# A change to a kernel

A Trainium2 kernel in raw Bass for eight cores. Each change is traced through the code before it is run; then its result is given, and at the end why.

## The inputs

From the reference program:

~~~python
D_MODEL = 1024
BATCH = 1
SEQ = 2048
DEPTH = 1
CHUNK = 64
HEAD_DIM = 64
ROPE_THETA = 10000.0
EPS = 1e-6
NEG_INF = -1e30
SWA_Q_HEADS = 8
SWA_KV_HEADS = 2
SWA_GROUP = SWA_Q_HEADS // SWA_KV_HEADS
SWA_WINDOW = 128
SWA_WINDOW_CHUNKS = SWA_WINDOW // CHUNK
SWA_Q_W = SWA_Q_HEADS * HEAD_DIM
SWA_KV_W = SWA_KV_HEADS * HEAD_DIM
SGU_GROUPS = 4
SGU_GROUP_WIDTH = 64
SGU_WIDTH = SGU_GROUPS * SGU_GROUP_WIDTH
SGU_BLOCK = 128
MEM_LEN = 256
MEM_HEADS = 4
MEM_WIDTH = MEM_HEADS * HEAD_DIM
N_BRANCHES = 3
D_FF = 4 * D_MODEL
IN_COLS = SWA_Q_W + 2 * SWA_KV_W + 2 * SGU_WIDTH + MEM_WIDTH
MIX_WIDTH = SWA_Q_W + SGU_WIDTH + MEM_WIDTH
IN_SPLITS = (SWA_Q_W, SWA_Q_W + SWA_KV_W, SWA_Q_W + 2 * SWA_KV_W,
             SWA_Q_W + 2 * SWA_KV_W + 2 * SGU_WIDTH)
kernel_name = 'hybrid_chunk_causal_gated_block'
_drawn_inputs = setup_inputs
def setup_inputs(seed: int = 0) -> dict:
    key = jax.random.key(seed)
    ks = jax.random.split(key, 24)
    f32 = jnp.float32
    nrm = lambda k, shp, scale: jax.random.normal(k, shp, f32) * scale
    gain = lambda k, shp: 1.0 + 0.02 * jax.random.normal(k, shp, f32)
    x = jax.random.normal(ks[0], (BATCH, SEQ, D_MODEL), f32)
    mem = jax.random.normal(ks[1], (BATCH, MEM_LEN, D_MODEL), f32)
    offset = jax.random.randint(ks[2], (BATCH,), 0, 65536, dtype=jnp.int32)
    positions = (offset[:, None] + jnp.arange(SEQ, dtype=jnp.int32)[None, :]).astype(jnp.int32)
    w_branch = jnp.concatenate([
        nrm(ks[13], (DEPTH, SWA_Q_W, D_MODEL), SWA_Q_W ** -0.5),
        nrm(ks[14], (DEPTH, SGU_WIDTH, D_MODEL), SGU_WIDTH ** -0.5),
        nrm(ks[15], (DEPTH, MEM_WIDTH, D_MODEL), MEM_WIDTH ** -0.5)], axis=1)
    return {
        'x': x,
        'mem': mem,
        'positions': positions,
        'attn_norm_g': gain(ks[3], (DEPTH, D_MODEL)),
        'w_in': nrm(ks[4], (DEPTH, D_MODEL, IN_COLS), D_MODEL ** -0.5),
        'swa_sinks': nrm(ks[5], (DEPTH, SWA_Q_HEADS), 1.0),
        'sgu_ln_g': gain(ks[6], (DEPTH, SGU_WIDTH)),
        'sgu_ln_b': nrm(ks[7], (DEPTH, SGU_WIDTH), 0.02),
        'sgu_w_s': nrm(ks[8], (DEPTH, SGU_GROUPS, SGU_BLOCK, SGU_BLOCK), SGU_BLOCK ** -0.5),
        'sgu_b_s': 1.0 + nrm(ks[9], (DEPTH, SGU_GROUPS, SGU_BLOCK), 0.1),
        'mem_norm_g': gain(ks[10], (DEPTH, D_MODEL)),
        'w_mem_kv': nrm(ks[11], (DEPTH, D_MODEL, 2 * MEM_WIDTH), D_MODEL ** -0.5),
        'w_gate': nrm(ks[12], (DEPTH, D_MODEL, N_BRANCHES * D_MODEL), D_MODEL ** -0.5),
        'b_gate': nrm(ks[16], (DEPTH, N_BRANCHES * D_MODEL), 0.02),
        'w_branch': w_branch,
        'w_out': nrm(ks[17], (DEPTH, D_MODEL, D_MODEL), D_MODEL ** -0.5),
        'ffn_norm_g': gain(ks[18], (DEPTH, D_MODEL)),
        'w_ff1': nrm(ks[19], (DEPTH, D_MODEL, D_FF), D_MODEL ** -0.5),
        'w_ff2': nrm(ks[20], (DEPTH, D_FF, D_MODEL), D_FF ** -0.5),
        'final_norm_g': gain(ks[21], (D_MODEL,)),
    }
def setup_inputs(seed=0):
    import zlib
    import numpy as np
    out = dict(_drawn_inputs(seed))
    spreads = {}
    factors = {'attn_norm_g': 4.737,
     'swa_sinks': 64.0,
     'sgu_ln_g': 22.508,
     'sgu_ln_b': 21.743,
     'mem_norm_g': 8.0,
     'b_gate': 8.0,
     'ffn_norm_g': 12.668,
     'final_norm_g': 7.593,
     'sgu_b_s': 3.725}
    for name, (base, spread) in spreads.items():
        noise = np.random.default_rng([zlib.crc32(name.encode()), seed]).standard_normal(out[name].shape)
        drawn = base * np.exp(spread * noise) if base else spread * noise
        out[name] = __import__('jax').numpy.asarray(drawn.astype(out[name].dtype))
    for name, factor in factors.items():
        out[name] = (out[name] * factor).astype(out[name].dtype)
    return out
~~~

## The kernel

This version passes the check below. Parts that the changes do not touch are left out, as marked.

~~~python
import concourse.bass as bass
from concourse import mybir
from contextlib import ExitStack
F32 = mybir.dt.float32
F32R = mybir.dt.float32r
I32 = mybir.dt.int32
ACT = mybir.ActivationFunctionType
ALU = mybir.AluOpType
AX = mybir.AxisListType
CORES = 8
P = 128
D = 1024
KC = D // P
SEQ = 2048
T = SEQ // CORES
CH = 64
HALO = CH
TH = HALO + T
NCH = T // CH
NT = T // P
MEM = 256
MT = MEM // P
EPS = 1e-6
SCALE = CH ** -0.5
GELU_C, GELU_S = 0.044715, 0.7978845608028654
MASKED = -1e31
WINDOWS = (0, HALO, TH - P)
FIRST, TOGETHER = 4, 4
PAIR = 2 * TH + 2 * TOGETHER * P
ATTEND = 0
Q_S, V_S, U_S, Z_S, QM_S = 4, 5, 6, 8, 10
PROJ, MEM_STRIPS, GATES, BRANCH, OUT, QUARTERS = 12, 4, 24, 8, 8, 4
# ... lines 33 to 37 left out
STRIPS = FF0 + QUARTERS * 2 * KC
HALVED = FIRST
RAW_SLOTS, W_SLOTS = 4, 4
WARM = 8
LO_AHEAD = W_SLOTS - 1
C_GATTN, C_GMEM, C_GFFN, C_GFIN = 0, 8, 16, 24
C_BGATE = 32
C_SINK = 56
C_INVF, C_SIGN, C_HALFPI, C_MASK = 60, 61, 62, 63
GAINS = 64
C_BS = GAINS
C_LNG = C_BS + 2 * P
C_LNB = C_LNG + 256
C_WS = C_LNB + 256
C_ALL = C_WS + 4 * P
ST_MAX, ST_NEGM, ST_SINKEXP, ST_SUM, ST_RDEN = 0, 4, 8, 12, 16
ST_BN, ST_LN, ST_LNRSTD = 20, 32, 36
ST_MS, ST_RSTD, ST_MEM_MS, ST_MEM_RSTD, ST_Y_MS, ST_Y_RSTD = 40, 44, 48, 50, 52, 54
ST_X1_SUM, ST_R2, ST_Y_SUM = 56, 58, 60
ST_QSCALE = 48 + 16
TWO_PI_PARTS = (6.28125, 0.00193023681640625, 5.062669515609741e-06, 7.6936233e-09)
ROUND = 12582912.0
def build(nc, xw, memT, early, weights, small, gfin, yT):
    ctx = ExitStack()
    with ctx:
        def sb(name, shape, dt=F32):
            return ctx.enter_context(nc.sbuf_tensor(name, shape, dt))
        def sem(name):
            return ctx.enter_context(nc.semaphore(name))
# ... lines 67 to 69 left out
        RAW = [sb(f"RAW{j}", [P, D]) for j in range(RAW_SLOTS)]
        W_hi = [sb(f"W_hi{j}", [P, D], F32R) for j in range(W_SLOTS)]
        W_lo = [sb(f"W_lo{j}", [P, D], F32R) for j in range(W_SLOTS)]
        XW = sb("XW", [P, GAINS + FIRST * PAIR])
        mem_x = sb("mem_x", [P, KC * MEM])
        G = sb("G", [P, GATES * T])
        C = sb("C", [P, C_ALL - GAINS])
        HB = sb("HB", [P, GATES])
        EARLY = sb("EARLY", [P, TH + P], I32)
# ... lines 79 to 85 left out
        KM, VM = sb("KM", [P, 2 * MEM]), sb("VM", [P, MT * 256])
        v_tok = sb("v_tok", [P, NCH * P])
        probsT, ff_rows = sb("probsT", [P, 1024]), sb("ff_rows", [P, 4 * T])
        st = sb("st", [P, 66])
        neg_sink = sb("neg_sink", [P, 4])
        mh, one = sb("mh", [P, 1]), sb("one", [P, 1])
        PS = ctx.enter_context(nc.psum_tensor("PS", [P, 8 * 512], F32))
        def bank(i, n=512, o=0):
            return PS[:, 512 * i + o:512 * i + o + n]
# ... lines 95 to 106 left out
        x2 = G[:, KC * T:2 * KC * T].rearrange("p (t c) -> p t c", t=NT)
        x1_tok = G[:, 2 * KC * T:3 * KC * T].rearrange("p (t c) -> p t c", t=NT)
        gain_row = mem_x[:, 0:D]
# ... lines 110 to 117 left out
        y_stored = [sem(f"y_stored{j}") for j in range(4)]
        gain_loaded = sem("gain_loaded")
        early_loaded, rest_loaded = (sem(n) for n in ("early_loaded", "rest_loaded"))
        names = """half_hi half_lo w_hi w_lo strip_done act_evicted dve_evicted setup hb_ready power_set warm_set
            x_hi h_ready x_squared x_sum x_stat x_ms x_rstd x_rows_ready x_spread x_rstd_ready
            mem_hi mem_ready mem_squared mem_sum mem_stat mem_ms mem_rstd mem_rows_ready mem_spread mem_rstd_ready
            angle_step angle trig rope_scaled q_scaled k_swapped k_step k_ready q_swapped q_step q_ready
            v_turned v_copied z_step z_y_ready z_tanh z_ready
            ln_stat ln_var ln_step ln_rstd ln_x ln_gx ln_ready sgu_mixed sgu_bias sgu_o sgu_hi sgu_ready
            scored masked row_max neg_max shifted exp_done den_done rden_done p_ready turned probsT_copied pv_done o_hi o_ready
            gate_ready term_ready merged_sum merged_hi merged_ready
            x1_ready hf_hi hf_ready x1_turned x1_copied x1_sum x1_ms r2_ready
            ff1_evicted hid_hi hid_sq hid_ready first_done x2_ready x2_sum x2_sums x2g_ready
            x2_ms y_rstd y_ready""".split()
        sig = {n: sem(n) for n in names}
        def place(h):
            return 2 * (h % 2) + h // 2
        def acc(half, t):
            return bank(4 + 2 * half + t)
        ff1_strip = lambda q, j: FF0 + q * 2 * KC + j
        ff2_strip = lambda q, m: FF0 + q * 2 * KC + KC + m
        hidden = lambda q: (M_hi, M_lo) if q % 2 == 0 else (O_hi, O_lo)
        def dve_evictions(s):
            return s - V_S + 1 - (MEM0 - QM_S if s >= MEM0 else 0)
        program = ctx.enter_context(nc.Block())
        @program.sync
        def _(sp):
            def load(s):
                if s >= FIRST + RAW_SLOTS:
                    sp.wait_ge(sig["w_lo"], s - RAW_SLOTS - FIRST + 1)
                sp.dma_start(RAW[s % RAW_SLOTS][:], weights[s - FIRST, :, :]).then_inc(raw_loaded[s % RAW_SLOTS], 16)
            half = KC * MEM // 2
            for j in range(FIRST):
                part = slice(GAINS + j * PAIR if j else 0, GAINS + (j + 1) * PAIR)
                sp.dma_start(XW[:, part], xw[:, part]).then_inc(first_loaded[j], 16)
            load(4)
            load(5)
            sp.dma_start(EARLY[:], early[:, :]).then_inc(early_loaded, 16)
            for s in range(6, 8):
                load(s)
            for j in range(2):
                part = slice(j * half, (j + 1) * half)
                sp.dma_start(mem_x[:, part], memT[:, part]).then_inc(mem_loaded[j], 16)
                load(8 + j)
            sp.dma_start(C[:], small[:, :]).then_inc(rest_loaded, 16)
            for s in range(10, FF0 + 4):
                load(s)
            sp.wait_ge(sig["turned"], NCH + NT)
            sp.dma_start(gain_row, gfin[0:1, :].partition_broadcast(P).squeeze(1)).then_inc(gain_loaded, 16)
            for s in range(FF0 + 4, STRIPS):
                load(s)
            for j in range(4):
                half, t = j % 2, j // 2
                sp.wait_ge(sig["y_ready"], j + 1)
                sp.dma_start(yT[:, 512 * j:512 * (j + 1)], x2[:, t, 512 * half:512 * (half + 1)]).then_inc(y_stored[j], 16)
            for j in range(4):
                sp.wait_ge(y_stored[j], 16)
        @program.tensor
        def _(pe):
            def product(s, k, out, hi, lo, start, stop, shared=False):
                w = slice(k * P, (k + 1) * P)
                wh, wl = W_hi[s % W_SLOTS][:, w], W_lo[s % W_SLOTS][:, w]
                pe.matmul(out, wh, hi, start=start, stop=False, skip_group_check=shared)
                pe.matmul(out, wh, lo, start=False, stop=False, skip_group_check=shared)
                return pe.matmul(out, wl, hi, start=False, stop=stop, skip_group_check=shared)
            def strip(s, out, src, pitch, first, width):
                pe.wait_ge(sig["w_lo"], s - HALVED + 1)
                for k in range(KC):
                    t = slice(k * pitch + first, k * pitch + first + width)
                    last = product(s, k, out, src[0][:, t], src[1][:, t], k == 0, k == KC - 1)
                last.then_inc(sig["strip_done"], 1)
            def bank_free(s):
                if s <= U_S:
                    pe.wait_ge(sig["act_evicted"], {V_S: 2, U_S: 1}[s])
                    return
                last = s - 4 if s - 2 in (Z_S, Z_S + 1, MEM0, MEM0 + 1) else s - 2
                if QM_S <= last < MEM0:
                    pe.wait_ge(sig["act_evicted"], last - QM_S + 6)
                else:
                    pe.wait_ge(sig["dve_evicted"], dve_evictions(last))
            def by_token(s, half, out, src, pitch, first, ready=None):
                pe.wait_ge(sig["w_lo"], s - HALVED + 1)
                for i in range(KC // 2):
# ... lines 201 to 213 left out
            def turn(out, in_):
                return pe.transpose(out, in_, ident)
            def spread(rows, out, starts, name):
                for j, t in enumerate(starts):
                    last = turn(out[:, t:t + P], rows[:, j * P:(j + 1) * P])
                last.then_inc(name, 1)
            def token_stat(src, out, starts, name):
                for j, t in enumerate(starts):
                    last = pe.matmul(out[:, j:j + 1], src[:, t:t + P], one[:], start=True, stop=True)
                last.then_inc(name, 1)
            H, O, M = (H_hi, H_lo), (O_hi, O_lo), (M_hi, M_lo)
# ... lines 225 to 238 left out
            def proj(s):
                if s >= V_S:
                    bank_free(s)
                at, width = (0, TH) if s == V_S else (HALO, T)
                strip(s, bank(4 if s == Q_S else s % 2, width), H, TH, at, width)
# ... lines 244 to 289 left out
            def swa_turn(n):
                pe.wait_ge(sig["p_ready"], (n + 1))
                for c in range(4):
                    last = turn(bank(4)[:, c * P:(c + 1) * P], probs[n % 2][:, c * P:(c + 1) * P])
                last.then_inc(sig["turned"], 1)
            def swa_pv(n):
                pe.wait_ge(sig["probsT_copied"], n + 1)
                if n == 0:
                    pe.wait_ge(sig["v_copied"], 1)
                pe.wait_ge(sig["o_ready"], n)
                for kv in range(2):
                    last = pe.matmul(bank(7)[CH * kv:CH * kv + CH, 0:256], v_tok[:, n * P + CH * kv:n * P + CH * kv + CH],
                                     probsT[:, 256 * kv:256 * kv + 256], start=True, stop=True)
                last.then_inc(sig["pv_done"], 1)
# ... lines 304 to 322 left out
            def mem_turn(t):
                pe.wait_ge(sig["p_ready"], (NCH + t + 1))
                for j in range(4 * MT):
                    last = turn(PS[:, 2048 + j * P:2048 + (j + 1) * P], probs[t % 2][:, j * P:(j + 1) * P])
                last.then_inc(sig["turned"], 1)
# ... lines 328 to 376 left out
            def strip_pair(s, outs, src, ready, late):
                for first, end in ((0, KC - late), (KC - late, KC)):
                    for j in range(2):
# ... lines 380 to 386 left out
                        if end == KC:
                            last.then_inc(sig["strip_done"], 1)
            pe.wait_ge(sig["dve_evicted"], dve_evictions(GATE0 + GATES - 1))
            strip_pair(OUT0, (bank(0, T), bank(1, T)), M, sig["merged_ready"], 2)
# ... lines 391 to 393 left out
            def ff1_bank(i):
                return bank((i + 2) % 3, T)
            def ff1(q):
                for j in range(KC):
                    i = q * KC + j
                    if i == 0:
                        pe.wait_ge(sig["x1_ready"], OUT - 1)
                        strip_pair(FF0, (ff1_bank(0), ff1_bank(1)), H, sig["hf_ready"], 1)
                    elif i >= 2:
                        if i == 2:
                            pe.wait_ge(sig["x1_ready"], OUT)
                        else:
                            pe.wait_ge(sig["ff1_evicted"], i - 2)
                        strip(ff1_strip(q, j), ff1_bank(i), H, T, 0, T)
                    if i == 3:
                        turn_x1()
            def turn_x1():
                for half in range(2):
                    for t in range(NT):
                        for j in range(4):
                            at = (4 * half + j) * T + t * P
                            last = turn(acc(half, t)[:, j * P:(j + 1) * P], x1[:, at:at + P])
                        last.then_inc(sig["x1_turned"], 1)
            def ff2(q):
                hi, lo = hidden(q)
                if q == 0:
                    pe.wait_ge(sig["x1_copied"], 4)
                for m in range(KC):
                    s, half, pair = ff2_strip(q, m), m // 4, m % 4
                    wh, wl = W_hi[s % W_SLOTS], W_lo[s % W_SLOTS]
                    pe.wait_ge(sig["w_lo"], s - HALVED + 1)
                    for t in range(NT):
                        for i in range(2):
                            k = 2 * pair + i
                            if half == 0 and t == 0:
                                pe.wait_ge(sig["hid_ready"], q * KC + k + 1)
                            tokens, cols = slice(k * T + t * P, k * T + (t + 1) * P), slice(512 * i, 512 * (i + 1))
                            begin, end = q == 0 and k == 0, q == QUARTERS - 1 and k == KC - 1
                            pe.matmul(acc(half, t), hi[:, tokens], wh[:, cols], start=begin, stop=False)
                            pe.matmul(acc(half, t), hi[:, tokens], wl[:, cols], start=False, stop=False)
                            last = pe.matmul(acc(half, t), lo[:, tokens], wh[:, cols], start=False, stop=end)
                        if t == 0 and q == QUARTERS - 1 and pair == 3:
                            last.then_inc(sig["first_done"], 1)
                    last.then_inc(sig["strip_done"], 1)
            for q in range(QUARTERS):
                ff1(q)
                ff2(q)
        @program.scalar
        def _(act):
            def split_hi(s):
                if s >= STRIPS:
                    return
                act.wait_ge(raw_loaded[s % RAW_SLOTS], 16 * (s // RAW_SLOTS))
                act.wait_ge(sig["strip_done"], s - W_SLOTS + 1)
                act.activation(W_hi[s % W_SLOTS][:], RAW[s % RAW_SLOTS][:], ACT.Copy).then_inc(sig["w_hi"], 1)
            def mean_square(src, c, n, name):
                act.activation(st[:, c:c + n], src, ACT.Copy, scale=1.0 / D, bias=EPS).then_inc(name, 1)
            def mem_hi(k):
                t = slice(k * MEM, (k + 1) * MEM)
                if k % 4 == 0:
                    act.wait_ge(mem_loaded[k // 4], 16)
                act.activation(M_hi[:, t], mem_x[:, t], ACT.Copy, scale=col(C_GMEM + k)).then_inc(sig["mem_hi"], 1)
            def x_hi(k):
                t = slice(k * TH, (k + 1) * TH)
                if k % 2 == 0:
                    act.wait_ge(first_loaded[k // 2], 16)
                act.activation(H_hi[:, t], x_at(k), ACT.Copy, scale=col(C_GATTN + k)).then_inc(sig["x_hi"], 1)
            def half_hi(k):
                j, part = k // 2, slice(k % 2 * TOGETHER * P, (k % 2 + 1) * TOGETHER * P)
                act.activation(W_hi[j][:, part], first_w(j)[:, part], ACT.Copy).then_inc(sig["half_hi"], 1)
            def evict(i):
                s = FIRST - 1 if i < TOGETHER else Q_S + i - TOGETHER
                act.wait_ge(sig["strip_done"], s + 1)
                dst = q_raw[:, i - 1, :] if i else k_raw[:]
                act.activation(dst, bank(i, T if i else TH), ACT.Copy).then_inc(sig["act_evicted"], 1)
            def evict_qm(j):
                act.wait_ge(sig["strip_done"], QM_S + j + 1)
                act.activation(qm[:, j * T:(j + 1) * T], bank((QM_S + j) % 2, T), ACT.Copy).then_inc(sig["act_evicted"], 1)
            def x_squares(j):
                t = slice(2 * j * TH, 2 * (j + 1) * TH)
                act.activation(x_sq[:, t], pairs[:, j, 0:2 * TH], ACT.Square).then_inc(sig["x_squared"], 1)
            def mem_squares(j):
                t = slice(2 * j * MEM, 2 * (j + 1) * MEM)
                if j % 2 == 0:
                    act.wait_ge(mem_loaded[j // 2], 16)
                act.activation(mem_sq[:, t], mem_x[:, t], ACT.Square).then_inc(sig["mem_squared"], 1)
# ... lines 480 to 532 left out
            def gelu_tanh():
                act.wait_ge(sig["z_y_ready"], 1)
                act.activation(z_y[:], z_y[:], ACT.Tanh, scale=GELU_S).then_inc(sig["z_tanh"], 1)
            def gate_slot(g):
                split_hi(GATE0 + g + W_SLOTS)
                act.wait_ge(sig["dve_evicted"], dve_evictions(GATE0 + g))
                act.activation(G3[:, g, :], gate_in[g % 2], ACT.Tanh, bias=HB[:, g:g + 1], scale=0.5)\
                    .then_inc(sig["gate_ready"], 1)
            def swa_exps(n):
                act.wait_ge(sig["neg_max"], n + 1)
                for c in range(4):
                    act.activation(probs[n % 2][:, c * P:(c + 1) * P], scores[:, c, 0:P], ACT.Exp, scale=SCALE,
                                   bias=st[:, ST_NEGM + c:ST_NEGM + c + 1],
                                   accum_out=st[:, ST_SUM + c:ST_SUM + c + 1]).then_inc(sig["exp_done"], 1)
                act.wait_ge(sig["shifted"], n + 1)
                act.activation(st[:, ST_SINKEXP:ST_SINKEXP + 4], st[:, ST_SINKEXP:ST_SINKEXP + 4], ACT.Exp)\
                    .then_inc(sig["exp_done"], 1)
            def mem_exps(t):
                act.wait_ge(sig["neg_max"], NCH + t + 1)
                for c in range(4):
                    act.activation(probs[t % 2][:, c * MEM:(c + 1) * MEM], scores[:, c, :], ACT.Exp,
                                   scale=st[:, ST_QSCALE + t:ST_QSCALE + t + 1],
                                   bias=st[:, ST_NEGM + c:ST_NEGM + c + 1],
                                   accum_out=st[:, ST_SUM + c:ST_SUM + c + 1]).then_inc(sig["exp_done"], 1)
            def turned_copy(i, width):
                act.wait_ge(sig["turned"], i + 1)
                act.activation(probsT[:, 0:width], PS[:, 2048:2048 + width], ACT.Copy).then_inc(sig["probsT_copied"], 1)
            def head_major(tile, k0, n, t0, width):
                return tile[:].rearrange("p (k t) -> p k t", t=T)[:, k0:k0 + n, t0:t0 + width]
            def swa_o(n):
                act.wait_ge(sig["pv_done"], n + 1)
                act.activation(head_major(O_hi, 0, 4, n * CH, CH), bank(7, 256).rearrange("p (s c) -> p s c", c=CH),
                               ACT.Copy).then_inc(sig["o_hi"], 1)
            def mem_o(t):
                act.wait_ge(sig["pv_done"], NCH + t + 1)
                act.activation(head_major(O_hi, 6, 2, t * P, P), bank(7, 256).rearrange("p (s c) -> p s c", c=P),
                               ACT.Copy).then_inc(sig["o_hi"], 1)
            def sgu_o():
                act.wait_ge(sig["sgu_o"], 1)
                act.activation(O_hi[:, 4 * T:6 * T].rearrange("p (j t) -> p j t", t=T), mixed, ACT.Copy).then_inc(sig["sgu_hi"], 1)
            def square_x2(half):
                for t in range(NT):
                    i, c = 2 * half + t, ST_Y_SUM + 2 * t + half
                    act.wait_ge(sig["x2_ready"], i + 1)
                    if half == 0:
                        act.wait_ge(sig["x1_sum"], NT)
                    else:
                        act.wait_ge(sig["x2_sum"], i - 1)
                    act.activation(ff_rows[:, 512 * t:512 * (t + 1)], x2[:, t, 512 * half:512 * (half + 1)], ACT.Square,
                                   accum_out=st[:, c:c + 1]).then_inc(sig["x2_sum"], 1)
            for g in range(GATES):
                if g == ATTEND:
                    swa_exps(0)
                gate_slot(g)
                for n in range(NCH):
                    if g == 3 * n + 2 + ATTEND:
# ... lines 589 to 608 left out
            for m in range(OUT):
                t = slice(m * T, (m + 1) * T)
                act.wait_ge(sig["x1_ready"], m + 1)
                act.activation(H_hi[:, t], x1[:, t], ACT.Copy, scale=col(C_GFFN + m)).then_inc(sig["hf_hi"], 1)
                split_hi(OUT0 + m + W_SLOTS)
            def ff1(q):
                hi = hidden(q)[0]
                for j in range(KC):
                    i = q * KC + j
                    act.wait_ge(sig["strip_done"], ff1_strip(q, j) + 1)
                    if i >= 2:
                        act.wait_ge(sig["hid_sq"], i - 1)
                    act.activation(relu[i % 2], bank((i + 2) % 3, T), ACT.Relu).then_inc(sig["ff1_evicted"], 1)
                    act.wait_ge(sig["ff1_evicted"], i + 1)
                    act.activation(hi[:, j * T:(j + 1) * T], relu[i % 2], ACT.Square).then_inc(sig["hid_hi"], 1)
                    split_hi(ff1_strip(q, j) + W_SLOTS)
                    if i in (4, 5):
                        for t in range(NT):
                            half = i - 4
                            act.wait_ge(sig["x1_turned"], 2 * half + t + 1)
                            act.activation(x1_tok[:, t, 512 * half:512 * (half + 1)], acc(half, t), ACT.Copy)\
                                .then_inc(sig["x1_copied"], 1)
                    if i in (6, 7):
                        t = i - 6
                        act.wait_ge(sig["x1_copied"], 4)
                        if t == 1:
                            act.wait_ge(sig["x1_sum"], 1)
                        act.activation(ff_rows[:], x1_tok[:, t, :], ACT.Square,
                                       accum_out=st[:, ST_X1_SUM + t:ST_X1_SUM + t + 1]).then_inc(sig["x1_sum"], 1)
            for q in range(QUARTERS):
                ff1(q)
                for m in range(KC):
                    split_hi(ff2_strip(q, m) + W_SLOTS)
                    if q == QUARTERS - 1 and m == 5:
                        square_x2(0)
            square_x2(1)
        @program.vector
        def _(dve):
            def split_lo(s):
                if s >= STRIPS:
                    return
                dve.wait_ge(sig["w_hi"], s - HALVED + 1)
                hi, lo, raw = W_hi[s % W_SLOTS], W_lo[s % W_SLOTS], RAW[s % RAW_SLOTS][:]
                dve.tensor_tensor(lo[:], raw, f32(hi[:]), ALU.subtract).then_inc(sig["w_lo"], 1)
            def rows_of(dst, c, n, ready, name):
                dve.wait_ge(ready, 1)
                dve.tensor_copy(dst[:, 0:n * P].rearrange("p (t c) -> p t c", c=P),
                                st[:, c:c + n].unsqueeze(2).to_broadcast([P, n, P])).then_inc(name, 1)
            def mem_low(k):
                t = slice(k * MEM, (k + 1) * MEM)
                dve.wait_ge(sig["mem_hi"], k + 1)
                dve.scalar_tensor_tensor(M_lo[:, t], mem_x[:, t], col(C_GMEM + k), f32(M_hi[:, t]), ALU.mult, ALU.subtract)\
                    .then_inc(sig["mem_ready"], 1)
            def x_low(k):
                t = slice(k * TH, (k + 1) * TH)
                dve.wait_ge(sig["x_hi"], k + 1)
                dve.scalar_tensor_tensor(H_lo[:, t], x_at(k), col(C_GATTN + k), f32(H_hi[:, t]), ALU.mult, ALU.subtract)\
                    .then_inc(sig["h_ready"], 1)
            def half_lo(k):
                j, part = k // 2, slice(k % 2 * TOGETHER * P, (k % 2 + 1) * TOGETHER * P)
                dve.wait_ge(sig["half_hi"], k + 1)
                dve.tensor_tensor(W_lo[j][:, part], first_w(j)[:, part], f32(W_hi[j][:, part]), ALU.subtract)\
                    .then_inc(sig["half_lo"], 1)
# ... lines 672 to 675 left out
            def fold(tile, width, i, squared, name):
                dve.wait_ge(squared, 4)
                n = width >> (i + 1)
                if i:
                    dve.wait_ge(name, i)
                dve.tensor_tensor(tile[:, 0:n], tile[:, 0:n], tile[:, n:2 * n], ALU.add).then_inc(name, 1)
# ... lines 682 to 687 left out
            def evict(s, dst, src, scale):
                dve.wait_ge(sig["strip_done"], s + 1)
                dve.tensor_tensor(dst, src, scale, ALU.mult).then_inc(sig["dve_evicted"], 1)
# ... lines 691 to 709 left out
            def scale_angles():
                dve.wait_ge(sig["trig"], 3)
                dve.tensor_tensor(SIN[:], SIN[:], x_rstd_bc[:], ALU.mult).then_inc(sig["rope_scaled"], 1)
                dve.tensor_tensor(COS[:], COS[:], x_rstd_bc[:], ALU.mult).then_inc(sig["rope_scaled"], 1)
            def turn_keys():
                dve.wait_ge(sig["k_swapped"], 4 * 16)
                dve.wait_ge(sig["rope_scaled"], 2)
                dve.tensor_tensor(k_rot[:], k_rot[:], SIN[:], ALU.mult).then_inc(sig["k_step"], 1)
                dve.tensor_tensor(k_raw[:], k_raw[:], COS[:], ALU.mult).then_inc(sig["k_step"], 1)
                dve.wait_ge(sig["k_step"], 2)
                dve.tensor_tensor(k_rot[:], k_rot[:], k_raw[:], ALU.add).then_inc(sig["k_ready"], 1)
# ... lines 721 to 730 left out
            def gelu_argument():
                dve.wait_ge(sig["dve_evicted"], QM_S - V_S)
                dve.scalar_tensor_tensor(z_y[:], z_raw[:], GELU_C, z_raw[:], ALU.mult, ALU.mult).then_inc(sig["z_step"], 1)
            def gelu_argument_rest():
                dve.wait_ge(sig["z_step"], 1)
                dve.scalar_tensor_tensor(z_y[:], z_y[:], 1.0, z_raw[:], ALU.add, ALU.mult).then_inc(sig["z_y_ready"], 1)
            def gelu_twice():
                dve.wait_ge(sig["z_tanh"], 1)
                dve.scalar_tensor_tensor(z_g[:], z_y[:], 1.0, z_raw[:], ALU.add, ALU.mult).then_inc(sig["z_ready"], 1)
# ... lines 740 to 747 left out
            def evict_tokens(s, dst, src, c):
                dve.wait_ge(sig["strip_done"], s + 2)
                for t in range(2):
                    cols = slice(256 * t, 256 * (t + 1))
                    dve.tensor_scalar(dst[:, cols], src[:, cols], st[:, c + t:c + t + 1], None, ALU.mult)\
                        .then_inc(sig["dve_evicted"], 1)
# ... lines 754 to 789 left out
            def gate_slot(g):
                if g >= 2:
                    dve.wait_ge(sig["gate_ready"], g - 1)
                evict(GATE0 + g, gate_in[g % 2], bank((GATE0 + g) % 2, T), own)
# ... lines 794 to 807 left out
            def mem_head(t):
                i = NCH + t
                dve.wait_ge(sig["scored"], i + 1)
                dve.tensor_reduce(st[:, ST_MAX:ST_MAX + 4], scores, AX.X, ALU.max).then_inc(sig["row_max"], 1)
                dve.wait_ge(sig["row_max"], i + 1)
                dve.wait_ge(sig["q_scaled"], 1)
                dve.tensor_scalar(st[:, ST_NEGM:ST_NEGM + 4], st[:, ST_MAX:ST_MAX + 4], st[:, ST_QSCALE + t:ST_QSCALE + t + 1],
                                  -1.0, ALU.mult, ALU.mult).then_inc(sig["neg_max"], 1)
            def normalise(i, width):
                p3 = probs[i % 2][:, 0:4 * width].rearrange("p (c k) -> p c k", k=width)
                dve.reciprocal(st[:, ST_RDEN:ST_RDEN + 4], st[:, ST_SUM:ST_SUM + 4]).then_inc(sig["rden_done"], 1)
                dve.wait_ge(sig["rden_done"], i + 1)
                dve.tensor_tensor(p3, p3, st[:, ST_RDEN:ST_RDEN + 4].unsqueeze(2).to_broadcast([P, 4, width]), ALU.mult)\
                    .then_inc(sig["p_ready"], 1)
            def swa_tail(n):
                dve.wait_ge(sig["exp_done"], 5 * (n + 1))
                dve.tensor_tensor(st[:, ST_SUM:ST_SUM + 4], st[:, ST_SUM:ST_SUM + 4],
                                  st[:, ST_SINKEXP:ST_SINKEXP + 4], ALU.add).then_inc(sig["den_done"], 1)
                dve.wait_ge(sig["den_done"], n + 1)
                normalise(n, P)
            def mem_tail(t):
                dve.wait_ge(sig["exp_done"], 5 * NCH + 4 * (t + 1))
                normalise(NCH + t, MEM)
            def low(k0, n, t0, width, i):
                view = lambda tile: tile[:].rearrange("p (k t) -> p k t", t=T)[:, k0:k0 + n, t0:t0 + width]
                dve.wait_ge(sig["o_hi"], i + 1)
                dve.tensor_tensor(view(O_lo), bank(7, 256).rearrange("p (s c) -> p s c", c=width), f32(view(O_hi)),
                                  ALU.subtract).then_inc(sig["o_ready"], 1)
            def layer_norm():
                dve.wait_ge(sig["z_ready"], 1)
                for t in range(NT):
                    bn, mv = slice(ST_BN + 6 * t, ST_BN + 6 * t + 6), slice(ST_LN + 2 * t, ST_LN + 2 * t + 2)
                    dve.bn_stats(st[:, bn], z_g[:, 256 * (NT + t):256 * (NT + t + 1)]).then_inc(sig["ln_stat"], 1)
                    dve.wait_ge(sig["ln_stat"], t + 1)
                    dve.bn_aggr(st[:, mv], st[:, bn]).then_inc(sig["ln_var"], 1)
# ... lines 843 to 862 left out
            def sgu_low():
                dve.wait_ge(sig["sgu_hi"], 1)
                dve.wait_ge(sig["sgu_o"], 1)
                own = lambda tile: tile[:, 4 * T:6 * T].rearrange("p (j t) -> p j t", t=T)
                dve.tensor_tensor(own(O_lo), mixed, f32(own(O_hi)), ALU.subtract)\
                    .then_inc(sig["sgu_ready"], 1)
# ... lines 869 to 914 left out
            def merged_low(m):
                t = slice(m * T, (m + 1) * T)
                dve.wait_ge(sig["merged_hi"], m + 1)
                dve.scalar_tensor_tensor(M_lo[:, t], term[m % 2][:, 0:T], 0.5, f32(M_hi[:, t]), ALU.mult, ALU.subtract)\
                    .then_inc(sig["merged_ready"], 1)
# ... lines 920 to 926 left out
            for m in range(OUT):
                t = slice(m * T, (m + 1) * T)
                dve.wait_ge(sig["strip_done"], OUT0 + m + 1)
                dve.tensor_tensor(x1[:, t], bank(m % 2, T), x_at(m, HALO), ALU.add).then_inc(sig["x1_ready"], 1)
                dve.wait_ge(sig["x1_ready"], m + 1)
                if m < OUT - 1:
# ... lines 933 to 938 left out
            def ff1(q):
                hi, lo = hidden(q)
                for j in range(KC):
                    i, t = q * KC + j, slice(j * T, (j + 1) * T)
                    dve.wait_ge(sig["ff1_evicted"], i + 1)
                    dve.tensor_tensor(hid[i % 2], relu[i % 2], relu[i % 2], ALU.mult).then_inc(sig["hid_sq"], 1)
                    dve.wait_ge(sig["hid_sq"], i + 1)
                    dve.wait_ge(sig["hid_hi"], i + 1)
                    dve.tensor_tensor(lo[:, t], hid[i % 2], f32(hi[:, t]), ALU.subtract).then_inc(sig["hid_ready"], 1)
                    split_lo(ff1_strip(q, j) + LO_AHEAD)
            def x2_of(half):
                for t in range(NT):
                    cols = slice(512 * half, 512 * (half + 1))
                    if t == 0:
                        dve.wait_ge(sig["first_done"], half + 1)
                    else:
                        dve.wait_ge(sig["strip_done"], ff2_strip(QUARTERS - 1, 4 * half + 3) + 1)
                    dve.scalar_tensor_tensor(x2[:, t, cols], acc(half, t), st[:, ST_R2 + t:ST_R2 + t + 1], x1_tok[:, t, cols],
                                             ALU.mult, ALU.add).then_inc(sig["x2_ready"], 1)
            for q in range(QUARTERS):
                ff1(q)
                if q == 0:
                    dve.wait_ge(sig["x1_sum"], NT)
                    dve.tensor_scalar(st[:, ST_R2:ST_R2 + NT], st[:, ST_X1_SUM:ST_X1_SUM + NT], 1.0 / D, EPS, ALU.mult, ALU.add)\
                        .then_inc(sig["x1_ms"], 1)
                    dve.wait_ge(sig["x1_ms"], 1)
                    dve.reciprocal(st[:, ST_R2:ST_R2 + NT], st[:, ST_R2:ST_R2 + NT]).then_inc(sig["r2_ready"], 1)
                for m in range(KC):
                    split_lo(ff2_strip(q, m) + LO_AHEAD)
                    if q == QUARTERS - 1 and m == 4:
                        dve.wait_ge(sig["r2_ready"], 1)
                        x2_of(0)
            x2_of(1)
            dve.wait_ge(gain_loaded, 16)
            for t in range(NT):
                dve.wait_ge(sig["x2_ready"], 3 + t)
                dve.wait_ge(sig["x2_sum"], 3 + t)
                dve.tensor_tensor(x2[:, t, :], x2[:, t, :], gain_row, ALU.mult).then_inc(sig["x2g_ready"], 1)
                if t == 0:
                    continue
                sums = st[:, ST_Y_SUM:ST_Y_SUM + 2 * NT].rearrange("p (t j) -> p t j", j=2)
                dve.tensor_tensor(st[:, ST_Y_MS:ST_Y_MS + NT], sums[:, :, 0], sums[:, :, 1], ALU.add).then_inc(sig["x2_sums"], 1)
            dve.wait_ge(sig["x2_sums"], 1)
            dve.tensor_scalar(st[:, ST_Y_MS:ST_Y_MS + NT], st[:, ST_Y_MS:ST_Y_MS + NT], 1.0 / D, EPS, ALU.mult, ALU.add)\
                .then_inc(sig["x2_ms"], 1)
            dve.wait_ge(sig["y_rstd"], 1)
            for j in range(4):
                half, t = j % 2, j // 2
                cols = slice(512 * half, 512 * (half + 1))
                dve.wait_ge(sig["x2g_ready"], t + 1)
                dve.tensor_scalar(x2[:, t, cols], x2[:, t, cols], st[:, ST_Y_RSTD + t:ST_Y_RSTD + t + 1], None, ALU.mult)\
                    .then_inc(sig["y_ready"], 1)
        @program.gpsimd
        def _(pool):
            def power(out, in_, width, name):
                return pool.tensor_tensor(out, in_, mh[:].to_broadcast([P, width]), ALU.pow).then_inc(name, 1)
            pool.memset(warm, 1.0).then_inc(sig["warm_set"], 1)
            pool.memset(mh[:], -0.5).then_inc(sig["power_set"], 1)
            pool.memset(one[:], 1.0).then_inc(sig["power_set"], 1)
            pool.wait_ge(sig["power_set"], 2)
            def swap_halves(dst, src, name):
                for j in range(4):
                    o = 32 * (j ^ 1)
                    pool.dma_start(dst[32 * j:32 * j + 32], src[o:o + 32]).then_inc(name, 16)
            pool.wait_ge(sig["act_evicted"], 1)
            swap_halves(k_rot, k_raw, sig["k_swapped"])
            pool.wait_ge(sig["x_ms"], 1)
            power(st[:, ST_RSTD:ST_RSTD + 3], st[:, ST_MS:ST_MS + 3], 3, sig["x_rstd"])
            pool.wait_ge(sig["act_evicted"], 5)
            swap_halves(q_rot, q_raw, sig["q_swapped"])
            pool.wait_ge(sig["mem_ms"], 1)
            power(st[:, ST_MEM_RSTD:ST_MEM_RSTD + MT], st[:, ST_MEM_MS:ST_MEM_MS + MT], MT, sig["mem_rstd"])
            for t in range(NT):
                c, v = ST_LNRSTD + t, ST_LN + 2 * t + 1
                pool.wait_ge(sig["ln_var"], t + 1)
                pool.tensor_scalar(st[:, c:c + 1], st[:, v:v + 1], 4.0 * EPS, None, ALU.add).then_inc(sig["ln_step"], 1)
                pool.wait_ge(sig["ln_step"], t + 1)
                power(st[:, c:c + 1], st[:, c:c + 1], 1, sig["ln_rstd"])
            for m in range(BRANCH):
                t3 = term[m % 2]
                pool.wait_ge(sig["term_ready"], m + 1)
                pool.tensor_tensor(t3[:, 0:T], t3[:, 0:T], t3[:, T:2 * T], ALU.add).then_inc(sig["merged_sum"], 1)
                pool.wait_ge(sig["merged_sum"], 2 * m + 1)
                pool.tensor_tensor(t3[:, 0:T], t3[:, 0:T], t3[:, 2 * T:3 * T], ALU.add).then_inc(sig["merged_sum"], 1)
            pool.wait_ge(sig["x2_ms"], 1)
            power(st[:, ST_Y_RSTD:ST_Y_RSTD + NT], st[:, ST_Y_MS:ST_Y_MS + NT], NT, sig["y_rstd"])
def layout(x, mem, positions, attn_norm_g, w_in, swa_sinks, sgu_ln_g, sgu_ln_b, sgu_w_s, sgu_b_s, mem_norm_g,
           w_mem_kv, w_gate, b_gate, w_branch, w_out, ffn_norm_g, w_ff1, w_ff2, final_norm_g):
    import numpy as np
    def feature_major(a):
        n = a.shape[0]
        return np.ascontiguousarray(a.reshape(n, KC, P).transpose(2, 1, 0)).reshape(P, KC * n)
    def strips(w):
        n = w.shape[1] // P
        return w.reshape(KC, P, n, P).transpose(2, 1, 0, 3).reshape(n, P, D)
    def blocks(w):
        return w.reshape(4, 2, P, 2, 512).transpose(3, 0, 2, 1, 4).reshape(8, P, D)
    def halves(w):
        return w.reshape(2, KC // 2, P, 256).transpose(0, 2, 1, 3).reshape(2, P, D)
    q_cols = np.concatenate([np.arange(CH) + CH * h for j in range(4) for h in (j, j + 4)])
    cols = np.concatenate([np.arange(512, 640), q_cols, np.arange(640, 1536)])
    rows = np.concatenate([q_cols, np.arange(512, D)])
    ff = []
    for q in range(QUARTERS):
        ff += [strips(w_ff1[0][:, q * D:(q + 1) * D]), blocks(w_ff2[0][q * D:(q + 1) * D])]
    w_in = w_in[0][:, cols]
    z, qm = 8 * P, 10 * P
    heads = strips(w_in[:, :z])
    first = heads[:TOGETHER].reshape(TOGETHER, P, FIRST, 2, P).transpose(2, 1, 3, 0, 4).reshape(FIRST, P, 2 * TOGETHER * P)
    weights = np.concatenate([heads[TOGETHER:], halves(w_in[:, z:qm]), strips(w_in[:, qm:]),
                              halves(w_mem_kv[0][:, 256:]), strips(w_mem_kv[0][:, :256]),
                              strips(w_gate[0]), strips(w_branch[0][rows]), strips(w_out[0])] + ff)
    chunked = lambda v: v.reshape(-1, P).T
    half = CH // 2
    freq = (10000.0 ** (-np.arange(half) / half)).astype(np.float32)
    sinks = np.repeat(swa_sinks[0].reshape(4, 2).T, CH, axis=0)
    b_s = np.repeat(sgu_b_s[0].reshape(2, 2, P).transpose(1, 0, 2).reshape(2, 2 * P), CH, axis=0)
    row = lambda v: np.broadcast_to(v.reshape(1, -1), (P, v.size))
    padded = np.concatenate([np.zeros((HALO, D), x.dtype), x[0]])
    positions = np.concatenate([np.zeros((1, HALO), positions.dtype), positions], axis=1)
    unit = np.eye(P, dtype=np.float32).view(np.int32)
    maps = []
    for c in range(CORES):
        fixed = np.zeros((P, 4), np.float32)
        fixed[:, 0] = np.tile(freq, 4)
        fixed[:, 1] = np.tile(np.repeat(np.array([-1, 1], np.float32), half), 2)
        fixed[:, 2] = np.pi / 2
        fixed[:, 3] = MASKED if c == 0 else 0.0
        small = np.concatenate([
            chunked(attn_norm_g[0]), chunked(mem_norm_g[0]), chunked(ffn_norm_g[0]), chunked(final_norm_g),
            chunked(b_gate[0]), sinks, fixed, b_s,
            row(sgu_ln_g[0]), row(sgu_ln_b[0]), sgu_w_s[0].transpose(2, 0, 1).reshape(P, 4 * P)], axis=1)
        gains, small = small[:, :GAINS], small[:, GAINS:]
        here = slice(c * T, c * T + TH)
        x_pairs = feature_major(padded[here]).reshape(P, FIRST, 2 * TH)
        xw = np.concatenate([gains, np.concatenate([x_pairs, first.transpose(1, 0, 2)], axis=2).reshape(P, FIRST * PAIR)], axis=1)
        maps.append({"xw": xw, "memT": feature_major(mem[0]),
                     "early": np.concatenate([np.broadcast_to(positions[:, here], (P, TH)), unit], axis=1), "weights": weights,
                     "small": np.ascontiguousarray(small), "gfin": np.ascontiguousarray(final_norm_g.reshape(1, D))})
    return maps
def kernel(**inputs):
# ... lines 1080 to 1084 left out
    aps = {n: nc.dram_tensor(n, a.shape, mybir.dt.from_np(a.dtype), kind="ExternalInput").ap() for n, a in maps[0].items()}
    yT = nc.dram_tensor("yT", (P, KC * T), F32, kind="ExternalOutput").ap()
    build(nc, yT=yT, **aps)
# ... lines 1088 to 1091 left out
~~~

## The check

Each version is built for the chip and then run in the instruction-level simulator with its race detector on. The run must end, and the outputs must be finite and agree with the reference within bounds. A version can fail by a data race, a semaphore race, a deadlock, NaN or inf, wrong values, a read of memory that it has not written, or a refusal by the build. The simulator fills memory that was never written with NaN and refuses most reads of bytes that still belong to an earlier tile.

## Change 1, to the kernel above

~~~diff
--- before.py
+++ after.py
@@ -127,7 +127,7 @@
             scored masked row_max neg_max shifted exp_done den_done rden_done p_ready turned probsT_copied pv_done o_hi o_ready
             gate_ready term_ready merged_sum merged_hi merged_ready
             x1_ready hf_hi hf_ready x1_turned x1_copied x1_sum x1_ms r2_ready
-            ff1_evicted hid_hi hid_sq hid_ready first_done x2_ready x2_sum x2_sums x2g_ready
+            ff1_evicted hid_hi hid_sq hid_ready first_done x2_ready x2_sum x2g_ready y_scaled
             x2_ms y_rstd y_ready""".split()
         sig = {n: sem(n) for n in names}
         def place(h):
@@ -139,6 +139,7 @@
         hidden = lambda q: (M_hi, M_lo) if q % 2 == 0 else (O_hi, O_lo)
         def dve_evictions(s):
             return s - V_S + 1 - (MEM0 - QM_S if s >= MEM0 else 0)
+        y_part = lambda j: x2[:, j // 2, 512 * (j % 2):512 * (j % 2 + 1)]
         program = ctx.enter_context(nc.Block())
         @program.sync
         def _(sp):
@@ -166,10 +167,9 @@
             sp.dma_start(gain_row, gfin[0:1, :].partition_broadcast(P).squeeze(1)).then_inc(gain_loaded, 16)
             for s in range(FF0 + 4, STRIPS):
                 load(s)
-            for j in range(4):
-                half, t = j % 2, j // 2
-                sp.wait_ge(sig["y_ready"], j + 1)
-                sp.dma_start(yT[:, 512 * j:512 * (j + 1)], x2[:, t, 512 * half:512 * (half + 1)]).then_inc(y_stored[j], 16)
+            for j in (0, 1, 3):
+                sp.wait_ge(sig["y_ready"], min(j, 2) + 1)
+                sp.dma_start(yT[:, 512 * j:512 * (j + 1)], y_part(j)).then_inc(y_stored[j], 16)
             for j in range(4):
                 sp.wait_ge(y_stored[j], 16)
         @program.tensor
@@ -418,23 +418,30 @@
                 hi, lo = hidden(q)
                 if q == 0:
                     pe.wait_ge(sig["x1_copied"], 4)
-                for m in range(KC):
+                def part(m, t):
                     s, half, pair = ff2_strip(q, m), m // 4, m % 4
                     wh, wl = W_hi[s % W_SLOTS], W_lo[s % W_SLOTS]
                     pe.wait_ge(sig["w_lo"], s - HALVED + 1)
+                    for i in range(2):
+                        k = 2 * pair + i
+                        if half == 0 and t == 0:
+                            pe.wait_ge(sig["hid_ready"], q * KC + k + 1)
+                        tokens, cols = slice(k * T + t * P, k * T + (t + 1) * P), slice(512 * i, 512 * (i + 1))
+                        begin, end = q == 0 and k == 0, q == QUARTERS - 1 and k == KC - 1
+                        pe.matmul(acc(half, t), hi[:, tokens], wh[:, cols], start=begin, stop=False)
+                        pe.matmul(acc(half, t), hi[:, tokens], wl[:, cols], start=False, stop=False)
+                        last = pe.matmul(acc(half, t), lo[:, tokens], wh[:, cols], start=False, stop=end)
+                    if t == 0 and q == QUARTERS - 1 and pair == 3:
+                        last.then_inc(sig["first_done"], 1)
+                    if t == 1:
+                        last.then_inc(sig["strip_done"], 1)
+                together = 4 if q == QUARTERS - 1 else KC
+                for m in range(together):
                     for t in range(NT):
-                        for i in range(2):
-                            k = 2 * pair + i
-                            if half == 0 and t == 0:
-                                pe.wait_ge(sig["hid_ready"], q * KC + k + 1)
-                            tokens, cols = slice(k * T + t * P, k * T + (t + 1) * P), slice(512 * i, 512 * (i + 1))
-                            begin, end = q == 0 and k == 0, q == QUARTERS - 1 and k == KC - 1
-                            pe.matmul(acc(half, t), hi[:, tokens], wh[:, cols], start=begin, stop=False)
-                            pe.matmul(acc(half, t), hi[:, tokens], wl[:, cols], start=False, stop=False)
-                            last = pe.matmul(acc(half, t), lo[:, tokens], wh[:, cols], start=False, stop=end)
-                        if t == 0 and q == QUARTERS - 1 and pair == 3:
-                            last.then_inc(sig["first_done"], 1)
-                    last.then_inc(sig["strip_done"], 1)
+                        part(m, t)
+                for t in range(NT):
+                    for m in range(together, KC):
+                        part(m, t)
             for q in range(QUARTERS):
                 ff1(q)
                 ff2(q)
@@ -579,7 +586,7 @@
                     else:
                         act.wait_ge(sig["x2_sum"], i - 1)
                     act.activation(ff_rows[:, 512 * t:512 * (t + 1)], x2[:, t, 512 * half:512 * (half + 1)], ACT.Square,
-                                   accum_out=st[:, c:c + 1]).then_inc(sig["x2_sum"], 1)
+                                   scale=1.0 / 32, accum_out=st[:, c:c + 1]).then_inc(sig["x2_sum"], 1)
             for g in range(GATES):
                 if g == ATTEND:
                     swa_exps(0)
@@ -642,6 +649,11 @@
                     if q == QUARTERS - 1 and m == 5:
                         square_x2(0)
             square_x2(1)
+            act.wait_ge(sig["x2g_ready"], 1)
+            act.wait_ge(sig["y_rstd"], 2)
+            act.activation(y_part(2), y_part(2), ACT.Copy, scale=st[:, ST_Y_RSTD + 1:ST_Y_RSTD + 2]).then_inc(sig["y_scaled"], 1)
+            act.wait_ge(sig["y_scaled"], 1)
+            act.dma_start(yT[:, 2 * 512:3 * 512], y_part(2)).then_inc(y_stored[2], 16)
         @program.vector
         def _(dve):
             def split_lo(s):
@@ -946,15 +958,14 @@
                     dve.wait_ge(sig["hid_hi"], i + 1)
                     dve.tensor_tensor(lo[:, t], hid[i % 2], f32(hi[:, t]), ALU.subtract).then_inc(sig["hid_ready"], 1)
                     split_lo(ff1_strip(q, j) + LO_AHEAD)
-            def x2_of(half):
-                for t in range(NT):
-                    cols = slice(512 * half, 512 * (half + 1))
-                    if t == 0:
-                        dve.wait_ge(sig["first_done"], half + 1)
-                    else:
-                        dve.wait_ge(sig["strip_done"], ff2_strip(QUARTERS - 1, 4 * half + 3) + 1)
-                    dve.scalar_tensor_tensor(x2[:, t, cols], acc(half, t), st[:, ST_R2 + t:ST_R2 + t + 1], x1_tok[:, t, cols],
-                                             ALU.mult, ALU.add).then_inc(sig["x2_ready"], 1)
+            def x2_of(half, t):
+                cols = slice(512 * half, 512 * (half + 1))
+                if t == 0:
+                    dve.wait_ge(sig["first_done"], half + 1)
+                else:
+                    dve.wait_ge(sig["strip_done"], ff2_strip(QUARTERS - 1, 4 * half + 3) + 1)
+                dve.scalar_tensor_tensor(x2[:, t, cols], acc(half, t), st[:, ST_R2 + t:ST_R2 + t + 1], x1_tok[:, t, cols],
+                                         ALU.mult, ALU.add).then_inc(sig["x2_ready"], 1)
             for q in range(QUARTERS):
                 ff1(q)
                 if q == 0:
@@ -967,27 +978,23 @@
                     split_lo(ff2_strip(q, m) + LO_AHEAD)
                     if q == QUARTERS - 1 and m == 4:
                         dve.wait_ge(sig["r2_ready"], 1)
-                        x2_of(0)
-            x2_of(1)
+                        for t in range(NT):
+                            x2_of(0, t)
+            sums = st[:, ST_Y_SUM:ST_Y_SUM + 2 * NT].rearrange("p (t j) -> p t j", j=2)
+            def y_of(j):
+                c = ST_Y_RSTD + j // 2
+                dve.wait_ge(sig["y_rstd"], j // 2 + 1)
+                dve.scalar_tensor_tensor(y_part(j), y_part(j), st[:, c:c + 1], gain_row[:, 512 * (j % 2):512 * (j % 2 + 1)],
+                                         ALU.mult, ALU.mult).then_inc(sig["y_ready"], 1)
+            dve.wait_ge(sig["x2_sum"], NT)
+            dve.tensor_scalar(st[:, ST_Y_MS:ST_Y_MS + NT], sums[:, :, 0], EPS, None, ALU.add).then_inc(sig["x2_ms"], 1)
             dve.wait_ge(gain_loaded, 16)
-            for t in range(NT):
-                dve.wait_ge(sig["x2_ready"], 3 + t)
-                dve.wait_ge(sig["x2_sum"], 3 + t)
-                dve.tensor_tensor(x2[:, t, :], x2[:, t, :], gain_row, ALU.mult).then_inc(sig["x2g_ready"], 1)
-                if t == 0:
-                    continue
-                sums = st[:, ST_Y_SUM:ST_Y_SUM + 2 * NT].rearrange("p (t j) -> p t j", j=2)
-                dve.tensor_tensor(st[:, ST_Y_MS:ST_Y_MS + NT], sums[:, :, 0], sums[:, :, 1], ALU.add).then_inc(sig["x2_sums"], 1)
-            dve.wait_ge(sig["x2_sums"], 1)
-            dve.tensor_scalar(st[:, ST_Y_MS:ST_Y_MS + NT], st[:, ST_Y_MS:ST_Y_MS + NT], 1.0 / D, EPS, ALU.mult, ALU.add)\
-                .then_inc(sig["x2_ms"], 1)
-            dve.wait_ge(sig["y_rstd"], 1)
-            for j in range(4):
-                half, t = j % 2, j // 2
-                cols = slice(512 * half, 512 * (half + 1))
-                dve.wait_ge(sig["x2g_ready"], t + 1)
-                dve.tensor_scalar(x2[:, t, cols], x2[:, t, cols], st[:, ST_Y_RSTD + t:ST_Y_RSTD + t + 1], None, ALU.mult)\
-                    .then_inc(sig["y_ready"], 1)
+            dve.tensor_tensor(y_part(2), y_part(2), gain_row[:, 0:512], ALU.mult).then_inc(sig["x2g_ready"], 1)
+            x2_of(1, 0)
+            for j in range(2):
+                y_of(j)
+            x2_of(1, 1)
+            y_of(3)
         @program.gpsimd
         def _(pool):
             def power(out, in_, width, name):
@@ -1020,8 +1027,6 @@
                 pool.tensor_tensor(t3[:, 0:T], t3[:, 0:T], t3[:, T:2 * T], ALU.add).then_inc(sig["merged_sum"], 1)
                 pool.wait_ge(sig["merged_sum"], 2 * m + 1)
                 pool.tensor_tensor(t3[:, 0:T], t3[:, 0:T], t3[:, 2 * T:3 * T], ALU.add).then_inc(sig["merged_sum"], 1)
-            pool.wait_ge(sig["x2_ms"], 1)
-            power(st[:, ST_Y_RSTD:ST_Y_RSTD + NT], st[:, ST_Y_MS:ST_Y_MS + NT], NT, sig["y_rstd"])
 def layout(x, mem, positions, attn_norm_g, w_in, swa_sinks, sgu_ln_g, sgu_ln_b, sgu_w_s, sgu_b_s, mem_norm_g,
            w_mem_kv, w_gate, b_gate, w_branch, w_out, ffn_norm_g, w_ff1, w_ff2, final_norm_g):
     import numpy as np
~~~

### Trace

1. The diff, hunk by hunk.
   - Names: `x2_sums` goes, `y_scaled` comes. `y_rstd`, `x2_ms` and `x2g_ready` stay.
   - `y_part(j)` names `x2[:, j//2, 512*(j%2) : ...]`.
   - Sync: stores j = 0, 1, 3 wait `y_ready` for `min(j, 2) + 1`. Store 2 leaves this queue.
   - Tensor: `ff2` is cut into `part(m, t)`. In the last quarter, m = 4..7 runs wholly for t=0 and then for t=1 (banks 6 and 7).
   - Scalar: `square_x2` gains `scale=1.0 / 32`. After `square_x2(1)` come waits on `x2g_ready` and `y_rstd`, an in-place scaling of part 2, and its store.
   - Vector: `x2_of(half, t)`, and a new tail with `y_of(j)`. `x2_ms` is now signalled from two half-row sums.
   - Gpsimd: `pool.wait_ge(sig["x2_ms"], 1)` and the `power(... sig["y_rstd"])` call are removed.

2. Names and operands. Does any removed name survive? `x2_sums` was used by one increment and one wait, and both are deleted. `y_scaled` is in the list. `sums` is defined before its use and `y_part` before the engine blocks. `y_of` passes a [P,1] SBUF scalar, an SBUF tensor and a 512-wide slice of `gain_row`, all starting at partition 0, so the two SBUF inputs share a quadrant. `act.dma_start` reads SBUF and writes DRAM, which the Trainium skill's DMA page allows from ACT. Nothing here stops the build.

3. Tensor order, early quarters. With q = 0, `together` is 8: m runs 0..7 with t = 0, 1 inside, and the second loop `range(8, 8)` is empty. Each m increments `strip_done` once, at t=1. This matches the old order.

4. Tensor order, last quarter. `together` is 4. For m = 0..3 both t run, and `first_done` becomes 1 at m=3, t=0. Then m = 4..7 with t=0 fills bank 6, and `first_done` becomes 2 at m=7. Then m = 4..7 with t=1 fills bank 7, with four `strip_done` increments. Are all four weight strips resident together? They take four different slots of `W_SLOTS = 4`. `split_hi(ff2_strip(3, 7))` waits for the strip four before it, m=3, to be done, which comes before the t=0 run. No strip follows m=7, because `if s >= STRIPS: return`. The lo half of m=7 is made by vector's `split_lo` at m=4, before `x2_of(0, t)`. So the PE never waits on a later `strip_done`, and no slot is overwritten.

5. PSUM sharing. Does vector read a bank that the PE writes? `x2_of(0, 0)` reads bank 4 after `first_done` 1, while the PE moves on to bank 5 and later 6. `x2_of(0, 1)` reads bank 5 after strip m=3 is done. `x2_of(1, 0)` reads bank 6 after `first_done` 2, while the PE writes bank 7. The banks differ. Each accumulation group sits in its own bank, so `start` (only q=0, k=0) clears no neighbour; k order within it is kept, since m still rises for each t.

6. First squares. Vector raises `x2_ready` to 1 and 2. Scalar's `square_x2(0)` writes columns 60 and 62 and raises `x2_sum` to 2. The scale squares to 1/1024, so each sum is already divided by D. Vector waits `x2_sum` for `NT` = 2, reads `sums[:, :, 0]`, which is columns 60 and 62, writes columns 52 and 53, and raises `x2_ms` to 1. Scalar may later write column 61, a different column, and only after `x2_ready` 3, which vector issues afterwards.

7. Part 2. Vector multiplies `y_part(2)` (row t=1, first half) by the gain. Scalar's square of that same half is i=1, covered by `x2_sum` at 2. The gain row is covered by `gain_loaded` 16. `x2g_ready` becomes 1. Vector's `x2_of(1, 0)` then waits `first_done` 2, which is reached, and `x2_ready` becomes 3. Scalar's i=2 square runs, since it needs `x2_ready` 3 and `x2_sum` 1, so `x2_sum` becomes 3.

8. `y_of(0)`. It begins with `dve.wait_ge(sig["y_rstd"], j // 2 + 1)`, which asks for 1. Who raises `y_rstd`? The old raiser was the last `power` call in the gpsimd block, whose `then_inc(name, 1)` received `sig["y_rstd"]`. The final hunk deletes that call together with its wait. The added lines hold increments of `strip_done`, `first_done`, `x2_sum`, `y_scaled`, `y_stored`, `x2_ready`, `y_ready`, `x2_ms` and `x2g_ready`, and none of `y_rstd`. The gpsimd block is printed in full and now ends with the merged-sum loop. The left-out lines are unchanged by this diff. In the old program the one wait for 1 had to follow this power, or it would have read the scale before it was made. The value therefore stays 0.

9. Could the wait be met some other way? `sp` raises only load and store semaphores. The other printed uses of `power` signal `x_rstd`, `mem_rstd` and `ln_rstd`. Nothing printed raises `y_rstd`, and `x2_ms` at 1 has no reader any more. The columns `ST_Y_RSTD` (54, 55) also have no printed writer, and the second halves' sums (columns 61 and 63) are never combined with the first.

10. How the stop spreads. Vector halts in `y_of(0)`, so `x2_of(1, 1)` never issues and `x2_ready` stays at 3. Scalar's i=3 square waits for 4. Behind it stands `act.wait_ge(sig["y_rstd"], 2)`, unreachable too. Sync waits `y_ready` for 1 and never issues store 0. `y_stored` stays 0 on all four. The tensor and gpsimd queues finish. This happens on every schedule, since it rests on a missing increment.

11. Other places. Would `min(j, 2) + 1` be right? Store 3 needs the third `y_ready` (parts 0, 1, 3), so the count fits. Would part 2's scaling race with the i=3 square? That square reads row t=1, second half, so there is no overlap, and the store waits on `y_scaled`. Both are sound but never reached. The reads of unwritten columns 54 and 55, and a mean square without its second halves, would be faults behind the halted wait, so they cannot show first.

12. Weighing. Everything up to `x2_ready` 3 is ordered and legal. The first certain failure is vector's wait on `y_rstd`, whose sole printed producer was removed. The forecast is a hang, met before any unwritten read or wrong value.

Verdict before the run: it deadlocks (chance of passing: 2 in 100).

### Result

The version deadlocked.

~~~text
DeadlockException: Deadlock detected!
simulate(): machine quiescent with 9 timeline(s) still parked — deadlock:
  Core 0: DVE is stuck at I-4812 (TensorScalarPtr, kernel.py:987): y_rstd (Sem214) is 0 and must be >= 1. Nothing found on this core adds to it.
  Core 0: ACT is stuck at I-4011 (EventSemaphore, just before kernel.py:588): x2_ready (Sem209) is 3 and must be >= 4. DVE I-4816 (TensorScalarPtr, kernel.py:967) would add 1, but comes 2 instructions after I-4812, where DVE is stuck.
  Core 0: SP is stuck at I-291 (DMACopy, kernel.py:172): y_ready (Sem215) is 0 and must be >= 1. DVE I-4812 (TensorScalarPtr, kernel.py:987) would add 1, but DVE is stuck at it; 2 more instructions would add to it.
  Core 0: PE is stuck at I-4887 (EventSemaphore, just after kernel.py:433): barrier_Pool_Activation_PE_DVE_SP_release (Sem97) is 0 and must be >= 1. PL I-4894 (EventSemaphore) would add 4, but comes 1 instruction after I-4893, where PL is stuck.
  Core 0: PL is stuck at I-4893 (EventSemaphore, just after kernel.py:1029): barrier_Pool_Activation_PE_DVE_SP_gather (Sem96) is 1 and must be >= 4. ACT I-4884 (Drain, just after kernel.py:656) would add 1, but comes 6 instructions after I-4011, where ACT is stuck; 2 more instructions would add to it.
~~~

## Trying a fix

Steps 8 to 10 found this: core 0's DVE stops at I-4812 with y_rstd at 0, and ACT stops behind it with x2_ready at 3. Step 9's missing second-half sums must be supplied too, so Pool must add column 61 or 63 before each power.

~~~diff
--- before.py
+++ after.py
@@ -1028,4 +1028,11 @@
                 pool.wait_ge(sig["merged_sum"], 2 * m + 1)
                 pool.tensor_tensor(t3[:, 0:T], t3[:, 0:T], t3[:, 2 * T:3 * T], ALU.add).then_inc(sig["merged_sum"], 1)
+            pool.wait_ge(sig["x2_ms"], 1)
+            for t in range(NT):
+                c, m, s = ST_Y_RSTD + t, ST_Y_MS + t, ST_Y_SUM + 2 * t + 1
+                pool.wait_ge(sig["x2_sum"], NT + t + 1)
+                pool.tensor_tensor(st[:, m:m + 1], st[:, m:m + 1], st[:, s:s + 1], ALU.add).then_inc(sig["x2_ms"], 1)
+                pool.wait_ge(sig["x2_ms"], t + 2)
+                power(st[:, c:c + 1], st[:, m:m + 1], 1, sig["y_rstd"])
 def layout(x, mem, positions, attn_norm_g, w_in, swa_sinks, sgu_ln_g, sgu_ln_b, sgu_w_s, sgu_b_s, mem_norm_g,
            w_mem_kv, w_gate, b_gate, w_branch, w_out, ffn_norm_g, w_ff1, w_ff2, final_norm_g):
~~~

Pool raises y_rstd to 1 after x2_sum 3 and to 2 after x2_sum 4. The first needs only x2_ready 3, which DVE gives before y_of(0); the second follows x2_of(1, 1), so no cycle remains. Each mean square holds both halves and EPS once. The new risk is x2_ms shared by DVE and Pool: Pool adds only after counting DVE's increment, so the counts 2 and 3 are ordered. A second fault in the tail is the remaining risk, and looks unlikely. Chance of passing: 93 in 100.

The patched version passed the check.

The pass confirms that the two `y_rstd` increments end the halt, and that neither missing half sums nor unwritten scales remain; it was not run on a chip. The patch cures the fault and gives up no part of the change. "Pool must add column 61 or 63" is too strong: vector did such adds before. "The first needs only `x2_ready` 3" holds for what vector still has to give, since vector raises `x2_ms` to 1 earlier. Pool itself waits for `x2_ms` 1, for `x2_sum` 3 and, before the power, for its own `x2_ms` 2.

## Why change 1 failed

The deciding rule is that a wait needs an increment that can run before it; the check's message shows it for `y_rstd`. Before the change, the single `power` over both columns came after `x2_ms` and both half sums, and vector's one wait for 1 followed it. A chip would hang too: the Trainium skill's page on debugging hangs names unsatisfiable semaphore waits as a cause. That is not run.

The trace in hindsight. The forecast was right. Step 8 decided it. Step 10 matches the message for DVE, ACT and SP, but its "The tensor and gpsimd queues finish" is false as reported: both finish their own work and are then parked at the closing barrier, PE on a release count of 0 and Pool on a gather count of 1 against 4. The faults named in steps 9 and 11, columns 54 and 55 without a writer and mean squares lacking the second halves, lay behind the halt and were not run; the patched version has neither, since its Pool loop fills both. The pass also supports the closures in steps 4 to 7 and 11 under the simulator. Step 8 could not read the left-out lines; it ruled out a raiser there by inference from the old program's single wait, and the message's "Nothing found on this core adds to it" confirms that.

To carry over. When a change deletes increments or raises the count that a wait asks for, list every semaphore concerned. For each remaining wait, find the increments that reach its count, and see that none of them depends on anything queued behind that wait.
